# A change to a kernel

A Trainium2 kernel in raw Bass. Each change is traced through the code before it is run; then its result is given, and at the end why.

## The inputs

From the reference program:

~~~python
D_MODEL = 1024
BATCH = 1
SEQ = 1024
DEPTH = 1
CONV_DIM = D_MODEL
CONV_KERNEL = 31
POOL_DIM = D_MODEL
POOL_WINDOWS = (2, 4, 8, 16)
N_POOL_GROUPS = len(POOL_WINDOWS)
POOL_GROUP_DIM = POOL_DIM // N_POOL_GROUPS
POOL_OUT_GROUP_DIM = D_MODEL // N_POOL_GROUPS
D_FF = 2816
FFN_KERNEL = 3
IN_COLS = 2 * CONV_DIM + POOL_DIM + 2 * D_MODEL
EPS = 1e-6
kernel_name = "hybrid_gated_conformer_pool_block"
_drawn_inputs = setup_inputs
def setup_inputs(seed: int = 0) -> dict:
    key = jax.random.key(seed)
    ks = jax.random.split(key, 20)
    f32 = jnp.float32
    nrm = lambda k, shape: jax.random.normal(k, shape, f32)
    L, D = DEPTH, D_MODEL
    return {
        "x": nrm(ks[0], (BATCH, SEQ, D)),
        "w_in": nrm(ks[1], (L, D, IN_COLS)) * D ** -0.5,
        "b_in": nrm(ks[2], (L, IN_COLS)) * 0.02,
        "conv_dw_w": nrm(ks[3], (L, CONV_KERNEL, CONV_DIM)) * CONV_KERNEL ** -0.5,
        "conv_dw_b": nrm(ks[4], (L, CONV_DIM)) * 0.02,
        "conv_ln_g": 1.0 + 0.05 * nrm(ks[5], (L, CONV_DIM)),
        "conv_ln_b": 0.02 * nrm(ks[6], (L, CONV_DIM)),
        "conv_w_out": nrm(ks[7], (L, CONV_DIM, D)) * CONV_DIM ** -0.5,
        "pool_w": nrm(ks[8], (L, N_POOL_GROUPS, POOL_GROUP_DIM, POOL_OUT_GROUP_DIM)) * POOL_GROUP_DIM ** -0.5,
        "pool_scale": 1.0 + 0.05 * nrm(ks[9], (L, D)),
        "mix_w_out": nrm(ks[10], (L, D, D)) * D ** -0.5,
        "norm_mix": 1.0 + 0.05 * nrm(ks[11], (L, D)),
        "ffn_w_up": nrm(ks[12], (L, D, 2 * D_FF)) * D ** -0.5,
        "ffn_dw_w": nrm(ks[13], (L, FFN_KERNEL, 2 * D_FF)) * FFN_KERNEL ** -0.5,
        "ffn_dw_b": nrm(ks[14], (L, 2 * D_FF)) * 0.02,
        "ffn_w_down": nrm(ks[15], (L, D_FF, D)) * D_FF ** -0.5,
        "norm_ffn": 1.0 + 0.05 * nrm(ks[16], (L, D)),
        "norm_final": 1.0 + 0.05 * nrm(ks[17], (D,)),
    }
def setup_inputs(seed=0):
    import zlib
    import numpy as np
    out = dict(_drawn_inputs(seed))
    spreads = {}
    factors = {'b_in': 6.445,
     'conv_dw_b': 4.413,
     'conv_ln_g': 2.858,
     'conv_ln_b': 8.0,
     'ffn_dw_b': 4.066,
     'pool_scale': 3.492,
     'norm_ffn': 2.711}
    for name, (base, spread) in spreads.items():
        noise = np.random.default_rng([zlib.crc32(name.encode()), seed]).standard_normal(out[name].shape)
        drawn = base * np.exp(spread * noise) if base else spread * noise
        out[name] = __import__('jax').numpy.asarray(drawn.astype(out[name].dtype))
    for name, factor in factors.items():
        out[name] = (out[name] * factor).astype(out[name].dtype)
    return out
~~~

## The kernel

This version passes the check below. Parts that the changes do not touch are left out, as marked.

~~~python
EPS = 1e-6
P = 128
SEQ = 1024
HALF = SEQ // 2
PARTS = 4
PART = SEQ // PARTS
DM = 1024
KT = DM // P
TAPS = 31
PHASE = (TAPS + 1) // 2
PAD = PHASE - 1
WINDOWS = (2, 4, 8, 16)
NG = len(WINDOWS)
WPAD = max(WINDOWS)
D_FF = 2816
FT = D_FF // P
CH = 8 * P
# ... lines 18 to 76 left out
def build(nc, x, xT, wstream, wffn, pool_w, params, outT):
# ... lines 78 to 84 left out
    FIRST = ((0, PART), (PART, HALF), (HALF, SEQ))
    NF = len(FIRST)
# ... lines 87 to 89 left out
    with ctx:
# ... lines 91 to 96 left out
        def sem(name):
            return ctx.enter_context(nc.semaphore(name))
        def sems(*names):
            return [sem(n) for n in names]
        TS = KT * SEQ
        h_hi, h_lo = sb("h_hi", TS, f32r), sb("h_lo", TS, f32r)
        res = sb("res", TS)
        cv, cv_r = two_views("cv", "cv_r", TS)
# ... lines 105 to 107 left out
        GLW = 2 * (PAD + HALF)
        tmp = sb("tmp", 2 * GLW + 2 * SEQ + WPAD)
# ... lines 110 to 115 left out
        ps = ctx.enter_context(nc.psum_tensor("ps", [P, 4 * SEQ], f32))
        def slot(n, a=0, b=SEQ):
            return ps[:, n * SEQ + a:n * SEQ + b]
        def bank(n, a=0, b=HALF):
            return ps[:, n * HALF + a:n * HALF + b]
        def tile(t, i, a=0, b=SEQ):
            return t[:, bass.ds(i * SEQ + a, b - a)]
        def span(h):
            return h * HALF, (h + 1) * HALF
        def part(p):
            return p * PART, (p + 1) * PART
        def par1(name, i):
            return par[:, bass.ds(i + _cols[name], 1)]
        csum = tmp[:, 2 * GLW:2 * GLW + SEQ]
        sgb = tmp[:, 2 * GLW + SEQ:2 * GLW + 2 * SEQ]
        def apart(t):
            return t.rearrange("p (m t) -> p t m", t=2)
        def planes(t):
            return t.rearrange("p (t m) -> p t m", t=2)
        def together(t):
            return t.rearrange("p (t m) -> p m t", t=2)
        def glu(c, odd, delay=0):
            return tmp[:, bass.ds((c % 2) * GLW + odd * (PAD + HALF) + PAD - delay, HALF)]
        def glu_planes(c):
            return planes(tmp[:, bass.ds((c % 2) * GLW, GLW)])[:, :, PAD:]
        def glu_both(c, delay=0):
            return cv[:, bass.ds(c * SEQ + PAD - delay, HALF)]
        sq = [tmp[:, i * GLW:i * GLW + SEQ] for i in range(2)]
# ... lines 144 to 148 left out
        raw_ffn = [tmp[:, 0:BLOCK], res[:, 0:BLOCK]]
        raw_down = [tmp[:, 0:BLOCK], raw[:, 0:BLOCK]]
        w_sum = [tmp[:, 3 * SEQ + 64 + i * HALF:3 * SEQ + 64 + (i + 1) * HALF] for i in range(2)]
        acc_a = [raw[:, 0:SEQ], tile(res, 2), tile(res, 4)]
        acc_b = [raw[:, SEQ:2 * SEQ], tile(res, 3), tile(res, 5)]
        v1 = [res[:, 6 * SEQ + i * HALF:6 * SEQ + (i + 1) * HALF] for i in range(2)]
        u2, u3 = (res[:, 7 * SEQ + i * HALF:7 * SEQ + (i + 1) * HALF] for i in range(2))
        g_in = [tmp[:, (2 + i) * SEQ:(3 + i) * SEQ] for i in range(2)]
# ... lines 157 to 160 left out
        def moving(h_t, m_t, name, k):
# ... lines 162 to 165 left out
            return tile(h_t, 4 * row + k, *span(col))
# ... lines 167 to 182 left out
            if name[0] == "T":
                at = (int(name[1]) - 1) * BLOCK + k * HALF
                return m_t[:, at:at + SEQ].rearrange("p (k n) -> p k n", k=2)
            row, col = int(name[1]) - 1, int(name[2]) - 1
            at = (4 * row + k) * SEQ
            return h_t[:, at:at + 2 * SEQ].rearrange("p (k n) -> p k n", k=2)[:, :, col * HALF:(col + 1) * HALF]
# ... lines 189 to 194 stand in the diff
                return w_hi[:, n * CH:(n + 1) * CH], w_lo[:, n * CH:(n + 1) * CH]
            a = (n - 2) * 2 * CH
            return ga_r[:, a:a + CH], ga_r[:, a + CH:a + 2 * CH]
        nf_total = tmp[:, 2 * SEQ:3 * SEQ]
        nf_sq = [tmp[:, 3 * SEQ + i * HALF:3 * SEQ + (i + 1) * HALF] for i in range(2)]
        nf_scale = tmp[:, SEQ:SEQ + PART]
        XW = WPAD + SEQ
        px = [cv[:, 6 * SEQ:6 * SEQ + XW], ga[:, 6 * SEQ:6 * SEQ + XW]]
        pst = [tmp[:, 2 * GLW + SEQ:2 * GLW + SEQ + XW], res[:, 6 * SEQ:6 * SEQ + XW]]
        pw_raw = res[:, 4 * SEQ:6 * SEQ]
        pp_hi = [ga_r[:, i * SEQ:(i + 1) * SEQ] for i in range(2)]
        pp_lo = [ga_r[:, (2 + i) * SEQ:(3 + i) * SEQ] for i in range(2)]
        GW = 4 * P
        pw_hi = [ga_r[:, (4 + i) * SEQ:(4 + i) * SEQ + GW] for i in range(2)]
        pw_lo = [ga_r[:, (4 + i) * SEQ + GW:(4 + i) * SEQ + 2 * GW] for i in range(2)]
# ... lines 210 to 216 stand in the diff
        inverted = sem("inverted")
        s1_half, s1_out, pool_mm = sems("s1_half", "s1_out", "pool_mm")
        var_done, std_done, bc_done = sems("var_done", "std_done", "bc_done")
        def norm(i, names):
            return {"nth": i + 1} | {n: sem(f"norm{i}_{n}") for n in names}
        n1 = [norm(p, ("val", "hi", "lo_v", "lo_p")) for p in range(NF)]
        pos_sum, third_half, val_half, first_glu = sems("pos_sum", "third_half", "val_half", "first_glu")
        pads, sums, pw_hi_done, pw_lo_done, p_mean, p_hi, p_lo = sems(
            "pads", "sums", "pw_hi_done", "pw_lo_done", "p_mean", "p_hi", "p_lo")
        gated = sem("gated")
        val_out, glu_done, conv_tap, conv_last, cv_done, cs_done, gb_done = sems(
            "val_out", "glu_done", "conv_tap", "conv_last", "cv_done", "cs_done", "gb_done")
        ln = norm(NF, ("mean", "d", "sq", "sum", "n", "z"))
        h_used, z_hi, z_lo = sems("h_used", "z_hi", "z_lo")
        co_a, co_m, co_hi, co_lo = sems("co_a", "co_m", "co_hi", "co_lo")
        x1_done = sem("x1_done")
        n2_sq, n2_sum = sems("n2_sq", "n2_sum")
        n2 = [norm(NF + 1 + h, ("val", "hi", "lo_v", "lo_p")) for h in range(2)]
        x1_loaded = sem("x1_kept_most")
        x1_back = [sem(f"x1_back{i}") for i in range(2)]
        x1_last = sem("x1_kept_last")
        t_sum, t_hi, t_lo = sems("t_sum", "t_hi", "t_lo")
        f_raw = [sem(f"f_raw{i}") for i in range(2)]
# ... lines 240 to 243 left out
        g_kept = [sem(f"g_kept{i}") for i in range(3)]
        g_back = [sem(f"g_back{i}") for i in range(2)]
# ... lines 246 to 248 left out
        nf = [norm(NF + 3 + h, ("sq", "sum", "out")) for h in range(len(FINAL))]
# ... lines 250 to 252 left out
        def wait(eng, s, v):
            if not (isinstance(v, int) and v <= 0):
                eng.wait_ge(s, v)
# ... lines 256 to 258 left out
        def _(sp):
            x_s, x_d = res[:, :].rearrange("p (k n) -> p k n", k=KT), xT.rearrange("(k p) n -> p k n", p=P)
            x_p = x.rearrange("(k p) n -> p k n", p=P)
            def load_positions(k0, k1):
                sp.dma_start(x_pos[:, k0 * SEQ:k1 * SEQ].rearrange("p (k n) -> p k n", k=k1 - k0),
                             x_p[:, k0:k1, :]).then_inc(pos_loaded[k0], 16)
            def load_x(p, k0, k1):
                a, b = FIRST[p]
                sp.dma_start(x_s[:, k0:k1, a:b], x_d[:, k0:k1, a:b]).then_inc(x_loaded[p][k0], 16)
            def load_weights(n):
                s = n % 2
                sp.dma_start(raw[:, s * CH:(s + 1) * CH], wstream[n * P:(n + 1) * P, :]).then_inc(raw_loaded[s], 16)
            load_positions(0, 1)
            load_positions(1, 2)
            load_weights(0)
# ... lines 274 to 289 stand in the diff
                    sp.dma_start(raw[:, s * CH:(s + 1) * CH],
                                 wstream[bass.ds((2 * i + s) * P, P), :]).then_inc(raw_loaded[s], 16)
            o_d = outT.rearrange("(k p) n -> p k n", p=P)
            def ffn_weights(b, dst, n):
                sp.wait_ge(f_wlo, n)
# ... lines 295 to 354 left out
        def _(pool):
# ... lines 356 to 362 left out
            def split(n, s, i):
                pool.wait_ge(raw_loaded[s], 16 * (i + 1))
                wait(pool, w_used, n - 3 if isinstance(n, int) and n < N_FIRST + 2 else n - 1)
                pool.sem_inc(split_go, 1)
                r, hi, lo = (t[:, s * CH:(s + 1) * CH] for t in (raw, w_hi, w_lo))
                pool.tensor_scalar(hi, r, 1.0, 0.0, ALU.mult, ALU.add).then_inc(w_hi_done, 1)
                pool.wait_ge(w_hi_done, n + 1)
# ... lines 370 to 376 stand in the diff
                    pool.memset(cv[:, i * SEQ:i * SEQ + PAD], 0.0).then_inc(glu_done, 1)
                    pool.tensor_tensor(glu_both(i), glu(i, 0), glu(i, 1), ALU.add).then_inc(glu_done, 1)
                if what == "cs":
                    pool.wait_ge(cv_done, i + 1)
                    wait(pool, cs_done, i)
                    pool.tensor_tensor(csum, csum, tile(cv, i), ALU.add).then_inc(cs_done, 1)
                if what == "gb":
                    pool.wait_ge(s1_out, out_of(TURN["b", i]))
                    pool.tensor_tensor(tile(res, i), sgb, tile(res, i), ALU.mult).then_inc(gb_done, 1)
                if what == "lo":
                    wait(pool, pool_mm, 2 * i)
# ... lines 388 to 390 left out
                if what == "w":
                    pool.wait_ge(pw_loaded, 16)
                    wait(pool, pool_mm, 2 * (i - 1))
                    r = pw_raw[:, i * GW:(i + 1) * GW]
                    pool.tensor_scalar(pw_hi[i % 2], r, 1.0, 0.0, ALU.mult, ALU.add).then_inc(pw_hi_done, 1)
# ... lines 396 to 398 left out
            def split_first(n):
                pool.wait_ge(raw_loaded[n % 2], 16 * (n // 2 + 1))
                r, (hi, lo) = raw[:, n % 2 * CH:(n % 2 + 1) * CH], first_w(n)
                pool.tensor_scalar(hi, r, 1.0, 0.0, ALU.mult, ALU.add).then_inc(w_hi_done, 1)
                pool.wait_ge(w_hi_done, n + 1)
                pool.tensor_tensor(lo, r, hi.bitcast(f32), ALU.subtract).then_inc(w_split, 1)
            def low_halves(z, a, b, bufs, ks=range(1, KT, 2)):
                for k in ks:
                    pool.wait_ge(z["hi"], k + 1)
                    val = bufs[k % 4] if bufs else tile(res, k, a, b)
                    pool.tensor_tensor(tile(h_lo, k, a, b), val, tile(h_hi, k, a, b).bitcast(f32),
# ... lines 410 to 417 stand in the diff
                for x in BESIDE.get(n, ()):
                    beside(x[:-1], int(x[-1]))
            def splits(i0, i1):
                with pool.Fori(i0, i1) as i:
                    for s in range(2):
# ... lines 423 to 425 left out
            for n in range(FIRST_LOW, N_FFN):
                split(n, n % 2, n // 2)
                low_halves(n2[0], *span(0), None, (2 * (n - FIRST_LOW) + 1,))
            for n in range(N_FFN, N_FFN + 2):
                split(n, n % 2, n // 2)
            for n in range(N_FFN + 2, NCHUNKS):
# ... lines 432 to 434 left out
                hi, lo = up_kept(cv_r, s), up_kept(ga_r, s)
                pool.tensor_scalar(hi, raw[:, s * CH:(s + 1) * CH], 1.0, 0.0, ALU.mult, ALU.add).then_inc(w_hi_done, 1)
                pool.wait_ge(w_hi_done, n + 1)
                pool.tensor_tensor(lo, raw[:, s * CH:(s + 1) * CH], hi.bitcast(f32), ALU.subtract).then_inc(w_split, 1)
            low_halves(n2[1], *span(1), None)
            def w_low(n, src):
                pool.wait_ge(f_whi, n + 1)
                hi = ring_part(w_hi, h_hi, cv_r, ring_slot(n))
                lo = ring_part(w_lo, h_lo, ga_r, ring_slot(n))
                pool.tensor_tensor(lo, src, hi.bitcast(f32), ALU.subtract).then_inc(f_wlo, 1)
            def quarter(t, i):
                return t[:, i * HALF:(i + 1) * HALF]
            for p in range(PLAIN, FT):
# ... lines 448 to 455 left out
                pool.tensor_tensor(w_sum[0], w21, w22, ALU.add).then_inc(f_sum, 1)
                pool.wait_ge(f_sum, done + 1)
                pool.tensor_tensor(w_sum[1], w_sum[0], w11, ALU.add).then_inc(f_sum, 1)
                pool.tensor_tensor(w21, w11, w21, ALU.add).then_inc(f_sum, 1)
# ... lines 460 to 467 left out
                pool.tensor_tensor(w12, w_sum[1], w12, ALU.add).then_inc(f_sum, 1)
# ... lines 469 to 477 left out
            last = [tile(res, k, *FINAL[2]) for k in range(KT - BY_POOL, KT)]
            for j in range(BY_POOL):
                pool.tensor_scalar(last[j], last[j], par1("norm_final", KT - BY_POOL + j), None, ALU.mult).then_inc(last_gain, 1)
            pool.wait_ge(last_scale, 1)
            for j in range(BY_POOL):
                pool.wait_ge(last_gain, j + 1)
                pool.tensor_tensor(last[j], last[j], nf_scale, ALU.mult).then_inc(last_out, 1)
        @block.scalar
        def _(act):
            def deviation(z, std, var, n=HALF // P):
                act.wait_ge(var_done, z["nth"] - NF)
                act.activation(small[:, std:std + n], var[:, 0:n], ACT.Sqrt, bias=eps[:, :]).then_inc(std_done, 1)
# ... lines 490 to 496 stand in the diff
                (a, b), std = FIRST[p], POS_STD[p]
                act.wait_ge(pos_sum, b // P)
                act.activation(small[:, std:std + (b - a) // P], small[:, POS_SUMS + a // P:POS_SUMS + b // P], ACT.Sqrt,
# ... lines 500 to 506 stand in the diff
            square_sum(0)
            square_sum(1)
# ... lines 509 to 548 stand in the diff
            def read_out(turn, second, second_val, out_ap, func, **kw):
                for h in range(2):
                    act.wait_ge(*((s1_half, turn + 1) if h == 0 else (second, second_val)))
                    hold(turn)
                    act.activation(out_ap[:, h * HALF:(h + 1) * HALF], slot(1, *span(h)), func, **kw).then_inc(s1_out, 1)
            def value(c, n):
                act.wait_ge(w_used, n + 1)
                wait(act, cv_done, c - 1)
                act.activation(glu_planes(c), apart(slot(0)), ACT.Identity, bias=par1("b_in", c)).then_inc(val_out, 1)
            def gate(c, turn, n):
                if c == 6:
                    act.wait_ge(p_lo, 2 * NG)
                for h in range(2):
                    act.wait_ge(*((s1_half, turn + 1) if h == 0 else (w_used, n + 1)))
                    act.activation(planes(tile(cv, c))[:, :, h * PART:(h + 1) * PART], apart(slot(1, *span(h))),
                                   ACT.Sigmoid, bias=par1("b_in", KT + c)).then_inc(s1_out, 1)
            def gate_a(c, turn, n):
                read_out(turn, w_used, n + 1, tile(ga, c), ACT.Sigmoid, bias=par1("b_in", 3 * KT + c))
            def gate_b(c, turn, n):
                wait(act, gb_done, c)
                if isinstance(c, int) and c == 0:
                    act.wait_ge(p_mean, 2 * NG)
                read_out(turn, w_used, n + 1, sgb, ACT.Sigmoid, bias=par1("b_in", 4 * KT + c))
            def pool_in(t, turn, n):
                wait(act, p_lo, 2 * (t // 2))
                read_out(turn, w_used, n + 1, px[t % 2][:, WPAD:], ACT.Identity, bias=par1("b_in", 2 * KT + t))
            def pool_hi(g):
                for j in range(2):
                    act.wait_ge(p_mean, 2 * g + j + 1)
                    wait(act, pool_mm, 2 * g)
                    act.activation(pp_hi[j], px[j][:, WPAD:], ACT.Copy).then_inc(p_hi, 1)
            def pool_out(g, turn):
                for m in range(2):
                    read_out(turn + m, pool_mm, 2 * g + m + 1, tile(res, 2 * g + m), ACT.Copy, scale=par1("scale", 2 * g + m))
# ... lines 583 to 598 left out
            def ln_squares(c0, c1):
                for c in range(c0, c1):
                    act.wait_ge(ln["d"], c + 1)
                    wait(act, ln["sum"], c - 1)
                    act.activation(sq[c % 2], tile(cv, c), ACT.Square).then_inc(ln["sq"], 1)
# ... lines 604 to 607 left out
            deviation(ln, 16, slot(3), KT)
            def ln_silu(c0, c1):
                for c in range(c0, c1):
                    act.wait_ge(ln["n"], c + 1)
                    act.activation(tile(cv, c), tile(cv, c), ACT.Silu, bias=par1("ln_b", c), scale=par1("ln_g", c)).then_inc(ln["z"], 1)
# ... lines 613 to 618 left out
            act.activation(tile(ga, KT - 1), slot(0), ACT.Sigmoid, bias=par1("b_in", 4 * KT - 1)).then_inc(s1_out, 2)
            for c in range(KT):
                act.wait_ge(*((h_used, c + 1) if c < KT - 1 else (w_used, N_OUT)))
                act.wait_ge(ln["z"], c + 1)
                act.activation(tile(h_hi, c), together(tile(cv, c)), ACT.Copy).then_inc(z_hi, 1)
            act.wait_ge(gb_done, KT - 1)
            act.activation(sgb, slot(1), ACT.Sigmoid, bias=par1("b_in", 5 * KT - 1)).then_inc(s1_out, 2)
            act.wait_ge(z_lo, KT)
            xr = xT.rearrange("(k p) n -> p k n", p=P)
            with act.Fori(0, KT // 2) as i:
                for j in range(2):
                    act.wait_ge(co_m, 2 * i + j + 1)
                    act.activation(tile(cv_r, 2 * i + j), tile(res, 2 * i + j), ACT.Copy).then_inc(co_hi, 1)
                act.wait_ge(co_lo, 2 * i + 2)
                act.dma_start(res[:, bass.ds(2 * i * SEQ, 2 * SEQ)].rearrange("p (k n) -> p k n", k=2),
# ... lines 634 to 637 left out
            def x1_square(t):
# ... lines 639 to 641 left out
                wait(act, n2_sum, t - 1)
                act.activation(sq2(t), half, ACT.Square).then_inc(n2_sq, 1)
                act.dma_start(kept[:, m, h * HALF:(h + 1) * HALF], half).then_inc(x1_last if h else x1_loaded, 16)
            def norm2_high(h, k):
                act.wait_ge(n2[h]["val"], k + 1)
                act.activation(tile(h_hi, k, *span(h)), tile(res, k, *span(h)), ACT.Copy).then_inc(n2[h]["hi"], 1)
# ... lines 648 to 657 left out
            def t_high(name, n_sum, src):
# ... lines 659 to 662 left out
                act.activation(four(cv_r, 2 * at), src, ACT.Copy).then_inc(t_hi, 1)
            def first_a(p, need):
# ... lines 665 to 667 left out
                act.activation(acc_a[p % 3], slot(2 * (p % 2)), ACT.Identity, bias=par1("ffn_b", p),
                               scale=par1("ffn_w", p * 3 + 2)).then_inc(f_acca, 1)
            def first_b(p, need):
# ... lines 671 to 673 left out
                act.activation(acc_b[p % 3], slot(2 * (p % 2) + 1), ACT.Identity, bias=par1("ffn_b", p + FT),
                               scale=par1("ffn_w", (p + FT) * 3 + 2)).then_inc(f_accb, 1)
# ... lines 676 to 678 left out
            def w_high(n, src):
# ... lines 680 to 685 left out
                act.activation(ring_part(w_hi, h_hi, cv_r, ring_slot(n)), src, ACT.Copy).then_inc(f_whi, 1)
# ... lines 687 to 699 left out
            def gated_high(f):
# ... lines 701 to 705 left out
                act.activation(g_tile(h_hi, cv_r, f), g_in[f % 2].rearrange("p (k n) -> p k n", k=2), ACT.Copy).then_inc(g_hi, 1)
            for h in range(2):
                act.wait_ge(n2[h]["lo_v"], KT // 2)
# ... lines 709 to 712 left out
            t_high("T1", 1, four(res, 0, 0))
# ... lines 714 to 716 left out
            t_high("T3", 2, four(res, 0, 1))
            for j in range(2):
                pair_high(PLAIN, j)
            t_high("T4", 4, four(res, 4, 0))
            pair_high(PLAIN, 2)
            act.wait_ge(t_lo, 4)
            for p in range(PLAIN, FT):
# ... lines 724 to 739 left out
                act.activation(v1[p % 2], slot(2 * (p % 2), 0, HALF), ACT.Copy).then_inc(f_v1, 1)
# ... lines 741 to 772 left out
            for m in range(4):
                act.wait_ge(dn_ev, KT + m + 1)
                wait(act, half_sum, m - 1)
                act.activation(nf_total if m == 0 else tmp[:, 3 * SEQ:4 * SEQ], tile(res, m), ACT.Square).then_inc(half_sq, 1)
            act.wait_ge(half_sum, 3)
            for f in range(len(FINAL)):
                n = FINAL[f][1] - FINAL[f][0]
                for m in range(4):
# ... lines 781 to 784 left out
                    act.activation(nf_sq[t % 2][:, 0:n], tile(res, 4 + m, *FINAL[f]), ACT.Square).then_inc(nf[f]["sq"], 1)
                    if f and m == 0:
                        deviation(nf[f - 1], 8 * (f - 1), bank(6, 4 * (f - 1)), (4, 2)[f - 1])
            deviation(nf[2], 16, bank(6, 8), 2)
            act.wait_ge(bc_done, nf[2]["nth"] + 1)
            act.activation(nf_scale, bank(1, 0, PART), ACT.Copy).then_inc(last_scale, 1)
        @block.vector
        def _(dve):
            def invert(z, std, n=HALF // P):
                dve.wait_ge(std_done, z["nth"])
                dve.reciprocal(small[:, std + n:std + 2 * n], small[:, std:std + n]).then_inc(inverted, 1)
            def normed(p, shared):
                z, (a, b) = n1[p], FIRST[p]
# ... lines 798 to 811 stand in the diff
                low(KT - 1)
            def settled(z, shared):
                dve.wait_ge(z["lo_v"], KT // 2 if shared else KT)
                if shared:
                    dve.wait_ge(z["lo_p"], KT // 2)
            dve.wait_ge(consts, 5)
            for c in range(2):
                for odd in range(2):
                    a = c * GLW + odd * (PAD + HALF)
                    dve.memset(tmp[:, a:a + PAD], 0.0).then_inc(pads, 1)
            dve.memset(csum, 0.0).then_inc(pads, 1)
# ... lines 823 to 828 stand in the diff
            for t in px + pst:
                dve.memset(t[:, 0:WPAD], 0.0).then_inc(pads, 1)
            taps_w = par[:, _cols["conv_w"]:_cols["conv_w"] + KT * TAPS].rearrange("p (c t) -> p c t", c=KT)
            both = both_w[:, :].rearrange("p (c t) -> p c t", c=KT)
# ... lines 833 to 849 stand in the diff
                acc_b, acc_e, acc_o = bank(4), bank(5), bank(6)
                n = 0
                for u in range(PHASE):
                    if u == at:
                        between()
                    back = PHASE - 1 - u
                    sums = [(acc_b, glu_both(c, back), both_w[:, bass.ds(c * PHASE + u, 1)]),
                            (acc_e, glu(c, 0, back), par1("conv_w", c * TAPS + 2 * u))]
                    if back:
                        sums.append((acc_o, glu(c, 1, back - 1), par1("conv_w", c * TAPS + 2 * u + 1)))
                    for acc, x, w in sums:
                        if u == 0:
                            dve.tensor_scalar(acc, x, w, None, ALU.mult).then_inc(conv_tap, 1)
                        else:
                            dve.wait_ge(conv_tap, base + n - 2)
                            out = x if acc is acc_o and back == 1 else acc
                            dve.scalar_tensor_tensor(out=out, in0=x, scalar=w, in1=acc, op0=ALU.mult,
                                                     op1=ALU.add).then_inc(conv_tap, 1)
                        n += 1
                even, odd = (cv[:, bass.ds(c * SEQ + i * HALF, HALF)] for i in range(2))
                bias = par1("conv_b", c)
                dve.wait_ge(conv_tap, base + n)
                dve.tensor_tensor(odd, acc_b, glu(c, 1), ALU.subtract).then_inc(conv_last, 1)
                dve.scalar_tensor_tensor(out=even, in0=glu(c, 1, 1), scalar=bias, in1=acc_e, op0=ALU.add,
                                         op1=ALU.add).then_inc(conv_last, 1)
                dve.wait_ge(conv_last, 2 * c + 2)
                dve.scalar_tensor_tensor(out=odd, in0=odd, scalar=bias, in1=acc_e, op0=ALU.add,
# ... lines 877 to 882 left out
            def pool_mean(g):
                w = WINDOWS[g]
                for j in range(2):
                    dve.wait_ge(s1_out, out_of(TURN["p", 2 * g + j]))
                    src, d, n = px[j], 1, 0
                    while d < w:
                        added(dve.tensor_tensor(pst[n][:, WPAD:], src[:, WPAD:], src[:, WPAD - d:WPAD - d + SEQ], ALU.add))
                        src, d, n = pst[n], 2 * d, 1 - n
                    e = _cols["edge"] + g * WPAD
                    added(dve.tensor_tensor(src[:, WPAD:2 * WPAD], src[:, WPAD:2 * WPAD], par[:, e:e + WPAD], ALU.mult))
                    dve.scalar_tensor_tensor(out=px[j][:, WPAD:], in0=src[:, WPAD:], scalar=1.0 / w, in1=px[j][:, WPAD:],
                                             op0=ALU.mult, op1=ALU.subtract).then_inc(p_mean, 1)
# ... lines 895 to 904 left out
            dve.tensor_tensor(csum, csum, tile(cv, KT - 1), ALU.add).then_inc(cs_done, 1)
            dve.wait_ge(ln["mean"], 2)
            def centre(c):
                dve.tensor_tensor(tile(cv, c), tile(cv, c), slot(2), ALU.subtract).then_inc(ln["d"], 1)
            def add_square(squared, summed, k):
                dve.wait_ge(squared, k + 1)
                wait(dve, summed, k)
                if k == 0:
                    dve.tensor_copy(csum, sq[0]).then_inc(summed, 1)
                else:
                    dve.tensor_tensor(csum, csum, sq[k % 2], ALU.add).then_inc(summed, 1)
# ... lines 916 to 922 left out
            for c in range(KT):
                dve.tensor_tensor(tile(cv, c), tile(cv, c), slot(2), ALU.mult).then_inc(ln["n"], 1)
            for c in range(KT):
                dve.wait_ge(z_hi, c + 1)
                dve.tensor_tensor(tile(h_lo, c), together(tile(cv, c)), tile(h_hi, c).bitcast(f32), ALU.subtract).then_inc(z_lo, 1)
            dve.wait_ge(s1_out, out_of(TURN["a", KT - 1]))
            dve.wait_ge(gb_done, KT)
            with dve.Fori(0, KT // 2) as i:
                for j in range(2):
                    m = 2 * i + j
                    dve.wait_ge(w_used, N_OUT + m + 1)
                    dve.tensor_tensor(tile(ga, m), slot(j), tile(ga, m), ALU.mult).then_inc(co_a, 1)
                    dve.wait_ge(co_a, m + 1)
                    dve.tensor_tensor(tile(res, m), tile(ga, m), tile(res, m), ALU.add).then_inc(co_m, 1)
                    dve.wait_ge(co_hi, m + 1)
                    dve.tensor_tensor(tile(ga_r, m), tile(res, m), tile(cv_r, m).bitcast(f32), ALU.subtract).then_inc(co_lo, 1)
            dve.wait_ge(xre_loaded, 16 * (KT // 2))
            def x1_add(t):
# ... lines 941 to 943 left out
                dve.tensor_tensor(half, bank(t % 4), half, ALU.add).then_inc(x1_done, 1)
            def add_square2(t):
# ... lines 946 to 950 left out
                else:
                    dve.wait_ge(n2_sum, t)
                    dve.tensor_tensor(csum[:, a:b], csum[:, a:b], sq2(t), ALU.add).then_inc(n2_sum, 1)
            def norm2(h, k):
# ... lines 955 to 958 left out
                dve.scalar_tensor_tensor(out=half, in0=half, scalar=par1("norm_ffn", k), in1=slot(2, *span(h)),
                                         op0=ALU.mult, op1=ALU.mult).then_inc(z["val"], 1)
                if k % 2:
                    dve.wait_ge(z["hi"], k)
                    dve.tensor_tensor(tile(h_lo, k - 1, *span(h)), tile(res, k - 1, *span(h)),
                                      tile(h_hi, k - 1, *span(h)).bitcast(f32), ALU.subtract).then_inc(z["lo_v"], 1)
# ... lines 965 to 986 left out
            dve.tensor_tensor(b22, b11, b22, ALU.add).then_inc(t_sum, 1)
# ... lines 988 to 993 left out
            def taps(p, f, acc, started, first_tap, done, s):
                dve.wait_ge(started, p + 1)
                for d, s_done in ((1, first_tap), (2, done)):
                    dve.scalar_tensor_tensor(out=acc[:, d:], in0=slot(s, 0, SEQ - d), scalar=par1("ffn_w", f * 3 + 2 - d),
                                             in1=acc[:, d:], op0=ALU.mult, op1=ALU.add).then_inc(s_done, 1)
# ... lines 999 to 1005 left out
            def gate(p):
                dve.wait_ge(f_gelu, p + 1)
                dve.wait_ge(f_cb, p + 1)
                dve.tensor_tensor(acc_b[p % 3], acc_a[p % 3], acc_b[p % 3], ALU.mult).then_inc(f_g, 1)
            def gated_low(f):
                dve.wait_ge(g_hi, f + 1)
                dve.tensor_tensor(g_tile(h_lo, ga_r, f), g_in[f % 2].rearrange("p (k n) -> p k n", k=2),
                                  g_tile(h_hi, cv_r, f).bitcast(f32), ALU.subtract).then_inc(g_lo, 1)
# ... lines 1014 to 1020 left out
            for p in range(PLAIN, FT):
# ... lines 1022 to 1056 left out
                dve.tensor_tensor(pc, u2, pc, ALU.add).then_inc(f_post, 1)
# ... lines 1058 to 1064 left out
            def evict(n):
# ... lines 1066 to 1070 left out
                dve.tensor_tensor(tile(res, m), slot(m % 4), tile(res, m), ALU.add).then_inc(dn_ev, 1)
# ... lines 1072 to 1081 left out
            for m in range(4):
                dve.wait_ge(half_sq, m + 1)
                if m:
                    wait(dve, half_sum, m - 1)
                    dve.tensor_tensor(nf_total, nf_total, tmp[:, 3 * SEQ:4 * SEQ], ALU.add).then_inc(half_sum, 1)
            def last_add(f, m):
# ... lines 1088 to 1091 left out
                dve.tensor_tensor(x, bank(t % 6, 0, FINAL[f][1] - FINAL[f][0]), x, ALU.add).then_inc(x2_done, 1)
            def last_square(f, m):
# ... lines 1094 to 1096 left out
                dve.tensor_tensor(nf_total[:, a:b], nf_total[:, a:b], nf_sq[(4 * f + m) % 2][:, 0:b - a], ALU.add).then_inc(nf[f]["sum"], 1)
            def final(f, k):
                if k == 0:
                    dve.wait_ge(bc_done, nf[f]["nth"])
                t = tile(res, k, *FINAL[f])
                dve.scalar_tensor_tensor(out=t, in0=t, scalar=par1("norm_final", k),
                                         in1=bank((7, 7, 0)[f], 0, FINAL[f][1] - FINAL[f][0]),
                                         op0=ALU.mult, op1=ALU.mult).then_inc(nf[f]["out"], 1)
# ... lines 1105 to 1117 left out
        def _(pe):
# ... lines 1119 to 1122 left out
            def half_tile(s, out, h, mov_hi, mov_lo, ready=None):
                for k in range(KT):
# ... lines 1125 to 1127 left out
                    last = three(out, w_hi[:, c:c + P], w_lo[:, c:c + P],
                                 tile(mov_hi, k, *span(h)), tile(mov_lo, k, *span(h)), k == 0, k == KT - 1)
                return last
            def project(n, s, dst, mov_hi, mov_lo, ready=None, half_sem=None):
                pe.wait_ge(w_split, n + 1)
                for h in range(2):
                    last = half_tile(s, slot(dst, *span(h)), h, mov_hi, mov_lo, ready)
                    if h or half_sem:
                        last.then_inc(w_used if h else half_sem, 1)
            def pair_part(n, dst, a, b, ready, used=None, half_sem=None, between={}):
# ... lines 1138 to 1140 left out
                for k, j in blocks:
# ... lines 1142 to 1148 left out
                    last = three(slot(dst + j, a, b), w_hi[:, c:c + P], w_lo[:, c:c + P],
                                 tile(h_hi, k, a, b), tile(h_lo, k, a, b), k == 0, k == KT - 1)
# ... lines 1151 to 1172 left out
            def low_of(z, shared):
                if not shared:
                    return lambda k: (z["lo_v"], k + 1)
                return lambda k: (z["lo_p"] if k % 2 else z["lo_v"], k // 2 + 1)
            pe.wait_ge(consts, 5)
            def broadcast1(p):
                broadcast(n1[p], n1_scale[p], POS_STD[p])
            def keep_busy(n):
                for _ in range(n):
                    nc.tensor.matmul(bank(0, 0, P), ones[:, :], ident[:, :], start=True, stop=True)
            def first(n, k, dst, a, b):
# ... lines 1184 to 1195 stand in the diff
                if k == LATE:
# ... lines 1197 to 1203 stand in the diff
                    last = first(n, k, n, *FIRST[1])
# ... lines 1205 to 1211 stand in the diff
            for k in range(KT):
                pe.wait_ge(*low_of(n1[2], True)(k))
                for n in range(2):
                    last = first(n, k, n, *span(1))
                    if k == KT - 1:
                        last.then_inc(w_used, 1)
            for k in range(KT):
                last = first(2, k, 3, *span(1))
# ... lines 1220 to 1222 left out
            for h in range(2):
                pe.wait_ge(s1_out, 2 * turn + h - 1)
                for k in range(KT):
                    last = first(N_FIRST - 1, k, 1, *span(h))
                last.then_inc(w_used if h else s1_half, 1)
            def through_slot1(kind_n, s, turn):
                pe.wait_ge(w_split, kind_n + 1)
                for h in range(2):
                    wait(pe, s1_out, 2 * turn + h - 1)
# ... lines 1232 to 1238 stand in the diff
                pe.wait_ge(p_lo, 2 * (g + 1))
                for m in range(2):
                    for h in range(2):
                        pe.wait_ge(s1_out, 2 * (turn + m) + h - 1)
                        for k in range(2):
                            c = (2 * k + m) * P
                            last = three(slot(1, *span(h)), pw_hi[g % 2][:, c:c + P], pw_lo[g % 2][:, c:c + P],
# ... lines 1246 to 1258 left out
                        through_slot1(2 * c + N_PAIRS + j, j, 2 * c + T_PAIRS + j)
            gate_pairs(PAIR0, MEAN_AT)
            for h in range(2):
                mean_of(slot(2, *span(h)), csum[:, h * HALF:(h + 1) * HALF], (cs_done, KT), ln["mean"])
            gate_pairs(MEAN_AT, MEAN_AT + 1)
            variance(slot(3), [((ln["sum"], KT), csum)], var_done, KT)
# ... lines 1265 to 1271 stand in the diff
            for k in range(KT):
                for h in range(2):
                    c = CH + k * P
                    last = three(slot(1, *span(h)), w_hi[:, c:c + P], w_lo[:, c:c + P], tile(h_hi, k, *span(h)),
                                 tile(h_lo, k, *span(h)), k == 0, k == KT - 1)
# ... lines 1277 to 1293 left out
            pairs(N_OUT, ((s1_out, out_of(TURN["a", KT - 1])), (s1_out, out_of(TURN["b", KT - 1]))), co_a, h_hi, h_lo, lambda h, k: (z_lo, k + 1))
            def variance2(h):
                variance(slot(3, *span(h)), [((n2_sum, KT * (h + 1)), csum[:, h * HALF:(h + 1) * HALF])], var_done)
            def broadcast2(h):
                broadcast(n2[h], slot(2, *span(h)), 32 + 8 * h)
            def half_job(out, a_hi, a_lo, h, ks, mov_hi, mov_lo, ready=None, used=True):
                for k in ks:
                    if ready:
                        pe.wait_ge(*ready(k))
                    last = three(out, a_hi[:, k * P:(k + 1) * P], a_lo[:, k * P:(k + 1) * P], tile(mov_hi, k, *span(h)),
                                 tile(mov_lo, k, *span(h)), k == 0, k == KT - 1)
                if KT - 1 in ks and used:
                    last.then_inc(w_used, 1)
            def mix(t, ks=range(KT)):
# ... lines 1308 to 1311 left out
                half_job(bank(t % 4), w_hi[:, c:c + CH], w_lo[:, c:c + CH], t // KT, ks, cv_r, ga_r,
# ... lines 1313 to 1323 left out
            def up(p, i, h):
# ... lines 1325 to 1328 left out
                half_job(slot(2 * p + i, *span(h)), a_hi, a_lo, h, range(KT), h_hi, h_lo, low_of(n2[h], True), h == 1)
# ... lines 1330 to 1345 left out
            def ring_tile(n, k):
                c = slice(k * P, (k + 1) * P)
                return ring_part(w_hi, h_hi, cv_r, ring_slot(n))[:, c], ring_part(w_lo, h_lo, ga_r, ring_slot(n))[:, c]
            def product(p, j, out, first):
# ... lines 1350 to 1352 left out
                for k in range(4):
                    a_hi, a_lo = ring_tile(n, k)
                    mm = three(out, a_hi, a_lo, moving(h_hi, cv_r, name, k), moving(h_lo, ga_r, name, k),
# ... lines 1356 to 1490 left out
~~~

## The check

Each version is built for the chip and then run in the instruction-level simulator with its race detector on. The run must end, and the outputs must be finite and agree with the reference within bounds. A version can fail by a data race, a semaphore race, a deadlock, NaN or inf, wrong values, a read of memory that it has not written, or a refusal by the build. The simulator fills memory that was never written with NaN and refuses most reads of bytes that still belong to an earlier tile.

## Change 1, to the kernel above

~~~diff
--- before.py
+++ after.py
@@ -189,6 +189,9 @@
         x_pos = cv
         n1_scale = [slot(2, a, b) for a, b in FIRST]
         POS_SUMS, POS_STD = 48, (0, 4, 8)
+        first_sig = tile(cv, 5)
+        def n1_val(p, k):
+            return bank(6 + k % 2, 0, PART) if p < NF - 1 else tile(res, k, *FIRST[p])
         N_FIRST = 4
         def first_w(n):
             if n < 2:
@@ -210,7 +213,7 @@
         gain_loaded, par_loaded, pw_loaded, out_stored = sems("gain_loaded", "par_loaded", "pw_loaded", "out_stored")
         xre_loaded = sem("xre_loaded")
         x_loaded = [{k: sem(f"x_loaded{p}{k}") for k in ((0,) if p == 1 else (0, 4))} for p in range(NF)]
-        pos_loaded = {k: sem(f"pos_loaded{k}") for k in (0, 1, 2, 4)}
+        pos_loaded = {k: sem(f"pos_loaded{k}") for k in (0, 1, 2, 3, 4, 6)}
         raw_loaded = [sem(f"raw_loaded{s}") for s in range(2)]
         split_go, w_hi_done, w_split, w_used = sems("split_go", "w_hi_done", "w_split", "w_used")
         consts, act_go, root_ready = sems("consts", "act_go", "root_ready")
@@ -274,16 +277,18 @@
             load_x(0, 0, 4)
             load_x(0, 4, KT)
             load_weights(1)
-            load_positions(2, 4)
+            load_positions(2, 3)
+            load_positions(3, 4)
             load_x(1, 0, KT)
             sp.wait_ge(w_split, 1)
             load_weights(2)
+            load_positions(4, 6)
+            load_positions(6, KT)
+            load_x(2, 0, 4)
             sp.dma_start(par[:, KT:], params[:, KT:]).then_inc(par_loaded, 16)
-            load_positions(4, KT)
-            load_x(2, 0, 4)
-            load_x(2, 4, KT)
             sp.wait_ge(w_split, 2)
             load_weights(3)
+            load_x(2, 4, KT)
             with sp.Fori(2, NCHUNKS // 2) as i:
                 for s in range(2):
                     sp.wait_ge(w_split, 2 * i + s - 1)
@@ -370,7 +375,7 @@
                 pool.tensor_tensor(lo, r, hi.bitcast(f32), ALU.subtract).then_inc(w_split, 1)
             def beside(what, i):
                 if what == "glu":
-                    pool.wait_ge(val_out, i + 1)
+                    pool.wait_ge(val_out, i)
                     pool.wait_ge(s1_out, out_of(TURN["g", i]))
                     pool.tensor_tensor(glu_planes(i), glu_planes(i), planes(tile(cv, i)), ALU.mult).then_inc(gated, 1)
                     pool.wait_ge(gated, i)
@@ -410,8 +415,9 @@
                                        ALU.subtract).then_inc(z["lo_p"], 1)
             for n in range(N_FIRST - 1):
                 split_first(n)
-            low_halves(n1[2], *FIRST[2], None)
+            low_halves(n1[2], *FIRST[2], None, (1, 3))
             split_first(N_FIRST - 1)
+            low_halves(n1[2], *FIRST[2], None, (5, 7))
             for n in range(2, 2 * LOOSE):
                 if n >= N_FIRST:
                     split(n, n % 2, n // 2)
@@ -490,7 +496,7 @@
             def root_table():
                 act.activation(small[:, 63:64], eps[:, :], ACT.Sqrt).then_inc(root_ready, 1)
             def square_sum(k):
-                act.wait_ge(pos_loaded[k if k < 2 else 2 if k < 4 else 4], 16)
+                act.wait_ge(pos_loaded[k if k < 4 else k // 2 * 2], 16)
                 x_k, at = x_pos[:, k * SEQ:(k + 1) * SEQ], POS_SUMS + k
                 act.activation(x_k, x_k, ACT.Square, accum_out=small[:, at:at + 1]).then_inc(pos_sum, 1)
             def deviation1(p):
@@ -500,7 +506,7 @@
                                bias=eps[:, :], scale=1.0 / DM).then_inc(std_done, 1)
             def high1(p, k):
                 act.wait_ge(n1[p]["val"], k + 1)
-                act.activation(tile(h_hi, k, *FIRST[p]), tile(res, k, *FIRST[p]), ACT.Copy).then_inc(n1[p]["hi"], 1)
+                act.activation(tile(h_hi, k, *FIRST[p]), n1_val(p, k), ACT.Copy).then_inc(n1[p]["hi"], 1)
             act.dma_start(par[:, 0:KT], params[:, 0:KT]).then_inc(gain_loaded, 16)
             act.wait_ge(consts, 5)
             root_table()
@@ -509,40 +515,38 @@
             deviation1(0)
             for k in range(KT):
                 high1(0, k)
-                if k in (5, 6):
-                    square_sum(k - 3)
-            deviation1(1)
+                if k in (3, 4):
+                    square_sum(k - 1)
+                if k == 4:
+                    deviation1(1)
             for k in range(KT):
                 high1(1, k)
-            for k in range(4, KT):
-                square_sum(k)
+                if k >= 4:
+                    square_sum(k)
             deviation1(2)
-            def first_value(c, h):
-                out = planes(tmp[:, c * GLW:(c + 1) * GLW])[:, :, PAD + h * PART:PAD + (h + 1) * PART]
-                act.activation(out, apart(slot((0, 3)[c], *span(h))), ACT.Identity,
-                               bias=par1("b_in", c)).then_inc(val_out if h else val_half, 1)
             def first_gate(h):
-                act.activation(planes(tile(cv, 0))[:, :, h * PART:(h + 1) * PART], apart(slot(1, *span(h))),
+                act.activation(planes(first_sig)[:, :, h * PART:(h + 1) * PART], apart(slot(1, *span(h))),
                                ACT.Sigmoid, bias=par1("b_in", KT)).then_inc(s1_out, 1)
+            def second_value(h):
+                out = planes(tmp[:, GLW:2 * GLW])[:, :, PAD + h * PART:PAD + (h + 1) * PART]
+                act.activation(out, apart(slot(3, *span(h))), ACT.Identity, bias=par1("b_in", 1)).then_inc(val_out if h else val_half, 1)
             act.wait_ge(par_loaded, 16)
             act.wait_ge(pads, 4)
             act.wait_ge(s1_half, 1)
             first_gate(0)
-            first_value(0, 0)
             high1(2, 0)
             high1(2, 1)
             act.wait_ge(third_half, 1)
-            first_value(1, 0)
+            second_value(0)
             for k in range(2, KT):
                 high1(2, k)
             act.wait_ge(w_used, 2)
             first_gate(1)
-            first_value(0, 1)
             act.wait_ge(n1[2]["lo_v"], KT // 2)
             act.wait_ge(n1[2]["lo_p"], KT // 2)
             act.dma_start(pw_raw, pool_w).then_inc(pw_loaded, 16)
             act.wait_ge(w_used, 3)
-            first_value(1, 1)
+            second_value(1)
             def hold(i):
                 if not isinstance(i, int):
                     act.sem_inc(act_go, 1)
@@ -798,14 +802,15 @@
                 def low(k):
                     if not (shared and k % 2):
                         dve.wait_ge(z["hi"], k + 1)
-                        dve.tensor_tensor(tile(h_lo, k, a, b), tile(res, k, a, b), tile(h_hi, k, a, b).bitcast(f32),
+                        dve.tensor_tensor(tile(h_lo, k, a, b), n1_val(p, k), tile(h_hi, k, a, b).bitcast(f32),
                                           ALU.subtract).then_inc(z["lo_v"], 1)
                 dve.wait_ge(bc_done, z["nth"])
                 for k in range(KT):
-                    x_k = tile(res, k, a, b)
                     if k in x_loaded[p]:
                         dve.wait_ge(x_loaded[p][k], 16)
-                    dve.scalar_tensor_tensor(out=x_k, in0=x_k, scalar=par1("norm_mix", k), in1=n1_scale[p],
+                    if p < NF - 1 and k >= 2:
+                        dve.wait_ge(z["lo_v"], k - 1)
+                    dve.scalar_tensor_tensor(out=n1_val(p, k), in0=tile(res, k, a, b), scalar=par1("norm_mix", k), in1=n1_scale[p],
                                              op0=ALU.mult, op1=ALU.mult).then_inc(z["val"], 1)
                     if k:
                         low(k - 1)
@@ -823,6 +828,8 @@
             dve.wait_ge(gain_loaded, 16)
             for p in range(NF):
                 invert(n1[p], POS_STD[p], (FIRST[p][1] - FIRST[p][0]) // P)
+                if p == 1:
+                    settled(n1[0], False)
                 normed(p, p == NF - 1)
             settled(n1[NF - 1], True)
             dve.wait_ge(par_loaded, 16)
@@ -833,17 +840,21 @@
             dve.tensor_copy(both[:, :, 0:1], taps_w[:, :, 0:1]).then_inc(pads, 1)
             dve.tensor_tensor(both[:, :, 1:], taps_w[:, :, 1::2], taps_w[:, :, 2::2], ALU.add).then_inc(pads, 1)
             dve.wait_ge(pads, 11)
-            dve.wait_ge(val_out, 1)
-            dve.wait_ge(s1_out, 2)
-            dve.tensor_tensor(glu_planes(0), glu_planes(0), planes(tile(cv, 0)), ALU.mult).then_inc(first_glu, 1)
-            dve.wait_ge(first_glu, 1)
             dve.memset(cv[:, 0:PAD], 0.0).then_inc(first_glu, 1)
-            dve.tensor_tensor(glu_both(0), glu(0, 0), glu(0, 1), ALU.add).then_inc(first_glu, 1)
-            dve.wait_ge(val_half, 2)
+            for h in range(2):
+                a = PAD + h * PART
+                dve.wait_ge(s1_out, h + 1)
+                dve.scalar_tensor_tensor(out=planes(tmp[:, 0:GLW])[:, :, a:a + PART], in0=apart(slot(0, *span(h))),
+                                         scalar=par1("b_in", 0), in1=planes(first_sig)[:, :, h * PART:(h + 1) * PART],
+                                         op0=ALU.add, op1=ALU.mult).then_inc(first_glu, 1)
+                dve.wait_ge(first_glu, 2 * h + 2)
+                even, odd = (tmp[:, i * (PAD + HALF) + a:i * (PAD + HALF) + a + PART] for i in range(2))
+                dve.tensor_tensor(cv[:, a:a + PART], even, odd, ALU.add).then_inc(first_glu, 1)
+            dve.wait_ge(val_half, 1)
             def conv(c, between=(), at=None):
                 base = c * (3 * PHASE - 1)
                 if isinstance(c, int) and c == 0:
-                    dve.wait_ge(first_glu, 3)
+                    dve.wait_ge(first_glu, 5)
                 else:
                     dve.wait_ge(glu_done, 2 * c)
                 wait(dve, cv_done, c)
@@ -1184,12 +1195,14 @@
                 hi, lo = first_w(n)
                 return three(slot(dst, a, b), hi[:, k * P:(k + 1) * P], lo[:, k * P:(k + 1) * P], tile(h_hi, k, a, b),
                              tile(h_lo, k, a, b), k == 0, k == KT - 1)
-            keep_busy(18)
+            keep_busy(14)
             broadcast1(0)
-            keep_busy(6)
+            keep_busy(12)
             pe.wait_ge(w_split, 1)
-            LATE = 4
+            LATE = 6
             for k in range(KT + LATE):
+                if k == KT + 1:
+                    broadcast1(1)
                 if k < KT:
                     pe.wait_ge(n1[0]["lo_v"], k + 1)
                     first(0, k, 0, *FIRST[0])
@@ -1197,7 +1210,6 @@
                     pe.wait_ge(w_split, 2)
                 if k >= LATE:
                     first(1, k - LATE, 1, *FIRST[0])
-            broadcast1(1)
             for k in range(KT):
                 pe.wait_ge(n1[1]["lo_v"], k + 1)
                 for n in range(2):
@@ -1205,7 +1217,7 @@
             last.then_inc(s1_half, 1)
             pe.wait_ge(w_split, 3)
             for k in range(KT):
-                if k == 4:
+                if k == 3:
                     broadcast1(2)
                 last = first(2, k, 3, *span(0))
             last.then_inc(third_half, 1)
@@ -1232,7 +1244,10 @@
                     last = half_tile(s, slot(1, *span(h)), h, h_hi, h_lo)
                     last.then_inc(w_used if h else s1_half, 1)
             def value(c, n, s):
-                wait(pe, val_out, c)
+                if c == 2:
+                    pe.wait_ge(first_glu, 4)
+                else:
+                    pe.wait_ge(val_out, c - 1)
                 project(n, s, 0, h_hi, h_lo)
             def pool_map(g, turn):
                 pe.wait_ge(pw_lo_done, g + 1)
@@ -1265,7 +1280,7 @@
             through_slot1(2 * (MEAN_AT + 1) + N_PAIRS, 0, 2 * (MEAN_AT + 1) + T_PAIRS)
             broadcast(ln, slot(2), 16)
             through_slot1(2 * (MEAN_AT + 1) + N_PAIRS + 1, 1, 2 * (MEAN_AT + 1) + T_PAIRS + 1)
-            pe.wait_ge(val_out, KT)
+            pe.wait_ge(val_out, KT - 1)
             project(N_OUT - 2, 0, 0, h_hi, h_lo)
             pe.wait_ge(w_split, N_OUT)
             pe.wait_ge(s1_out, out_of(TURN["b", KT - 2]))
~~~

### Trace

1. The hunks, in order.
 - Layout: adds `first_sig = tile(cv, 5)` and `n1_val(p, k)`. That is PSUM bank 6 or 7, columns 0..255, for p = 0, 1, and `res` in place for p = 2.
 - `pos_loaded` gets keys 0, 1, 2, 3, 4, 6.
 - SP: position loads are split, and `load_x(2, 4, KT)` moves behind `w_split` 2.
 - Pool: "glu" waits `val_out` i instead of i + 1. The low halves of part 2 are split around `split_first(3)`.
 - ACT: `square_sum` key, `high1` source and the order of squares and `deviation1(1)` change. `first_value` becomes `second_value`, and the gate goes to `first_sig`.
 - DVE: `normed` writes `n1_val` with `lo_v` waits, and `settled(n1[0], False)` is added. The GLU of c = 0 now runs straight from PSUM in two halves, and the waits on `first_glu` and `val_half` change.
 - PE: keep_busy counts, LATE = 6, broadcast1(1) at k = 9, broadcast1(2) at k = 3, `value` waits, and the final `val_out` KT - 1.

2. Are the position loads complete? Loads are (0,1), (1,2), (2,3), (3,4), (4,6), (6,8), so their keys match the dict. `k if k < 4 else k // 2 * 2` gives 0, 1, 2, 3, 4, 4, 6, 6. Each square waits on the DMA that holds its tile.

3. Can SP's new order hang? `load_x(2, 4, KT)` needs `w_split` 2. Pool's `split_first(0)` and `split_first(1)` need only `raw_loaded`, issued earlier. Pool then does chunk 2 (raw slot 0 reloaded after `w_split` 1), and low halves 1 and 3, needing hi 4. Those x tiles come from `load_x(2, 0, 4)`, already issued. `split_first(3)` needs weights 3, issued after `w_split` 2. Low halves 5 and 7 follow. `lo_p` reaches 1, 2, 3, 4 for k = 1, 3, 5, 7, as `k // 2 + 1` expects. No cycle.

4. PSUM staging in `normed(0)`, by hand.
 - k = 0: DVE writes bank 6, val = 1. ACT reads bank 6.
 - k = 1: DVE writes bank 7 while ACT may read bank 6. `low(0)` waits hi 1 and then reads bank 6; ACT may by then read bank 7.
 - k = 2: waits `lo_v` 1, so `low(0)` is finished, and hi 1 was seen. DVE writes bank 6. ACT may still read bank 7. `low(1)` waits hi 2, then reads bank 7 while ACT reads bank 6.
 - k = 7: waits `lo_v` 6, so bank 7's tile 5 is consumed. The final `low(7)` waits hi 8.
 ACT and DVE never hold one bank together. The Trainium skill's PSUM page says even two reads on one bank and quadrant collide, so the alternation matters; `if p < NF - 1 and k >= 2: dve.wait_ge(z["lo_v"], k - 1)` plus the hi wait provides it.

5. From part 0 to part 1: could k = 0 of part 1 overwrite bank 6, or k = 1 bank 7 before `low(7)`? `settled(n1[0], False)` waits `lo_v` 8 first, and every hi precedes its low. Closed.

6. Operand legality. The normalising instruction has in0 in SBUF `res` and in1 in PSUM bank 4, output fp32 in PSUM: one PSUM tensor input. `low` has one PSUM input. The new GLU instruction has in0 `slot(0)` in PSUM and in1 `first_sig` in SBUF. The limit of one PSUM tensor input holds in all three, and fp32 writes are 4-byte.

7. Does PE enter banks 6 and 7 too early? `first(2, k, 3, *span(0))` writes bank 6. Before it PE passed `pe.wait_ge(n1[1]["lo_v"], k + 1)` up to 8, so all ACT and DVE use of both banks has ended. keep_busy uses bank 0. The body of `broadcast` is left out; its call passes slot 2 as the output.

8. broadcast1(1) at k = 9 writes columns 256..511 of bank 4, where DVE read `n1_scale[0]`. At k = 7 PE waited `n1[0]["lo_v"]` 8, which follows every read of that scale. The slot 1 group open at that moment is in bank 2, so its accumulate bits are in another bank. Does it hang? It needs `std_done` 2: ACT squares 2 and 3 after high1 of k = 3 and 4, then `deviation1(1)` with `pos_sum` 4. ACT needs DVE's val 5, and DVE needs no later PE work. Then DVE inverts after `normed(0)`. Closed. broadcast1(2) at k = 3 writes bank 5 with the group in bank 6 open, also separate.

9. LATE = 6: k runs 0..13, slot 0 takes k = 0..7, and slot 1 takes 0..7 at k = 6..13 after `w_split` 2. Part 1 starts in banks 0 and 2 only after both groups end, so its start flag clears nothing still needed.

10. ACT's squares 4..7 come after high1(1, 4..7). Total `pos_sum` is 8 before `deviation1(2)`. `first_sig` overwrites cv tile 5 after that wait, so square 5 is complete.

11. GLU of c = 0. `memset` takes `first_glu` to 1, half 0's multiply to 2, its sum to 3, half 1's multiply to 4, its sum to 5. The waits `2 * h + 2` are 2 and 4, conv waits 5; one engine increments, in order. Half 0 waits `s1_out` 1, which ACT raised after `s1_half` 1, raised by PE's last part 1 matmul, so bank 0 is complete. Half 1 waits `s1_out` 2 after `w_used` 2, both span(1) groups. PE meanwhile writes banks 6, 1 and 3 (during half 0), then bank 7 and later 2 and 3, never the bank DVE reads.

12. Shapes. `apart(slot(0, *span(h)))` is [128, 2, 256]; out is planes of 527 columns at 15 + 256h, 256 wide; `first_sig` planes are 512 wide at 256h. (value + bias) * sigmoid equals the former result. The sums go to cv[15:271] and cv[271:527], exactly `glu_both(0)`, and the pad cv[0:15] is zeroed. The sigmoid no longer lies in tile 0, so these writes destroy nothing.

13. Reuse of slot 0 and cv tile 5. `value(2)` waits `first_glu` 4, the second multiply, hence both reads of slot 0 and of `first_sig`. Later gate(5) on ACT waits a `w_used` past that project, so the overwrite is ordered.

14. Count of `val_out`: `second_value(1)` gives 1, value(c) gives c. Pool's glu(i) waits i, PE's value(c) for c ≥ 3 waits c - 1, meaning value(c - 1) has left slot 0, and the last wait is KT - 1 = 7. `c == 2` could misbehave on a loop register; the call lines are left out, though `gate` compares `c == 6` in the same form.

15. `val_half`: only `second_value(0)` increments it, to 1, and DVE waits 1. This protects bank 6, conv's `acc_o`. The removed `val_out` 1 wait covered ACT's write of glu planes 0, now done by DVE itself.

16. Old in-place values in `res` of parts 0 and 1: visible readers were high1 and low, both redirected. The `pw_raw` load follows the n1[2] counts, after all reads of x.

17. Weighing: no fault appears in any printed line. The riskiest new access is the two-bank PSUM staging shared by ACT and DVE, closed by the `lo_v` k - 1 wait and `settled(n1[0], False)`. The residual risk lies in left-out lines: `broadcast`, the calls of `value`, and any unseen wait on `val_out`. The forecast is a pass.

Verdict before the run: it passes the check (chance of passing: 86 in 100).

### Result

The version passed the check. It also gave the right result on a Trainium2 chip.

## Why change 1 passed

A near version failed with a data race:

~~~text
PsumBankConflict: PSUM bank conflict (core 0): Activation READ(ps) and the earlier DVE WRITE(ps) both use PSUM bank 6, partitions 0-31, and nothing orders them: the earlier instruction is DVE instruction #8 and engine Activation is only synchronized with DVE instructions through #7.
[cut]
~~~

From that version to this one:

~~~diff
--- before.py
+++ after.py
@@ -192,5 +192,5 @@
         first_sig = tile(cv, 5)
         def n1_val(p, k):
-            return slot(3, k % 4 * PART, (k % 4 + 1) * PART) if p < NF - 1 else tile(res, k, *FIRST[p])
+            return bank(6 + k % 2, 0, PART) if p < NF - 1 else tile(res, k, *FIRST[p])
         N_FIRST = 4
         def first_w(n):
@@ -809,6 +809,6 @@
                     if k in x_loaded[p]:
                         dve.wait_ge(x_loaded[p][k], 16)
-                    if p < NF - 1 and k >= 4:
-                        dve.wait_ge(z["lo_v"], k - 3)
+                    if p < NF - 1 and k >= 2:
+                        dve.wait_ge(z["lo_v"], k - 1)
                     dve.scalar_tensor_tensor(out=n1_val(p, k), in0=tile(res, k, a, b), scalar=par1("norm_mix", k), in1=n1_scale[p],
                                              op0=ALU.mult, op1=ALU.mult).then_inc(z["val"], 1)
~~~

The easiest place to break was the staging of `n1_val(p, k)` in PSUM, which DVE writes while ACT reads the previous tile. `bank(6 + k % 2, 0, PART)` puts consecutive tiles in different banks. While ACT copies tile k in `high1`, DVE can write tile k + 1 only in the other bank. `low(k)` waits `hi` k + 1 before it reads tile k. The write of tile k + 2 returns to that bank only after `dve.wait_ge(z["lo_v"], k - 1)`, taken with the new index, has confirmed `low(k)`. `settled(n1[0], False)` closes the turn from part 0 to part 1.

The near version used `slot(3, k % 4 * PART, (k % 4 + 1) * PART)`. Tiles 0 and 1 both fell in bank 6, tiles 2 and 3 in bank 7, at disjoint columns. ACT, released by `val` 1, read tile 0 while DVE wrote tile 1. The message has ACT synchronised through DVE #7 and DVE #8 writing bank 6; these are likely the writes of tiles 0 and 1.

The deciding rule, from the PSUM skill page, is that two engines may not touch one bank and quadrant at once, even at disjoint columns; the message names only the bank and the partitions.

The trace in hindsight. The forecast was right. Step 4 decided it: it ran k = 0, 1, 2 and 7, showed that ACT and DVE never hold one bank together, and named the `lo_v` wait and the alternation as the guards. Step 5 closed the turn between parts. One reason in step 13 is inexact: the first half of `gate(5)` waits `s1_half`, and only the second half waits `w_used`. The order it claims still holds, because PE raises that `s1_half` after the project of `value(2)`. Steps 7 and 14 leaned on the left-out body of `broadcast` and the left-out calls of `value`; the pass settles for this version that neither breaks the check.

To carry over. When a change stages values in PSUM between a writing and a reading engine, map each index to its 2 KiB bank and check that the tile being written never shares a bank with the one being read; disjoint columns are not enough.
